# A change to a kernel

A Trainium2 kernel in raw Bass. Each change is traced through the code before it is run; then its result is given, and at the end why.

## The inputs

From the reference program:

~~~python
D_MODEL = 1024
BATCH = 1
SEQ = 512
DEPTH = 2
GRID_W = 64
CTX_LEN = 256
N_MIXERS = 3
HEAD_DIM = 64
ROPE_BASE = 10000.0
ROPE_PAIRS_PER_AXIS = HEAD_DIM // 4
Q_BLOCK = 128
NORM_EPS = 1e-6
NEG_INF = -1e30
DIFF_HEADS = D_MODEL // (2 * HEAD_DIM)
NA_HEADS = D_MODEL // HEAD_DIM
NA_KH_MAX = 8
NA_KW = 16
SWA_HEADS = D_MODEL // HEAD_DIM
SWA_KV_HEADS = SWA_HEADS // 4
SWA_WINDOW = 128
D_FF = 2816
CONV_W = 3
N_LAYERS_A = (DEPTH + N_MIXERS - 1) // N_MIXERS
N_LAYERS_B = (DEPTH + N_MIXERS - 2) // N_MIXERS
N_LAYERS_C = (DEPTH + N_MIXERS - 3) // N_MIXERS
DEPTH_2 = 1
CHUNK = 64
F_TINY = 1e-30
DN_HEADS = 4
DN_DK = 128
DN_DV = 128
DN_QK = DN_HEADS * DN_DK
DN_V = DN_HEADS * DN_DV
CONV_K = 3
HG_HEADS = 4
HG_DK = 128
HG_DV = 128
HG_K = HG_HEADS * HG_DK
HG_V = HG_HEADS * HG_DV
N_GROUPS = 4
EXPERTS_PER_GROUP = 8
N_EXPERTS = N_GROUPS * EXPERTS_PER_GROUP
TOP_K_IN_GROUP = 2
D_EXPERT = D_MODEL // 2
MOE_BLOCK = 128
N_IN = sum(IN_SIZES)
F32 = jnp.float32
def setup_inputs(seed=0):
    out = dict(first_inputs(seed))
    for name, value in second_inputs(seed + 1).items():
        if name != "x":
            out[name + "_2"] = value
    return out
def setup_inputs(seed=0):
    import zlib
    import numpy as np
    out = dict(_drawn_inputs(seed))
    spreads = {}
    factors = {'ffn_conv_b': 2.927,
     'ctx_2': 6.583,
     'c_ctx_2': 8.0,
     'b_ada_2': 2.958,
     'g_mix_2': 7.435,
     'g_ffn_2': 4.584,
     'g_final_2': 7.38,
     'dn_norm_g_2': 8.0,
     'hg_norm_g_2': 8.0,
     'b_router_grp_2': 37.717,
     'b_router_exp_2': 43.872}
    for name, (base, spread) in spreads.items():
        noise = np.random.default_rng([zlib.crc32(name.encode()), seed]).standard_normal(out[name].shape)
        drawn = base * np.exp(spread * noise) if base else spread * noise
        out[name] = jnp.asarray(drawn.astype(out[name].dtype))
    for name, factor in factors.items():
        out[name] = (out[name] * factor).astype(out[name].dtype)
    return out
~~~

## The kernel

This version passes the check below. Parts that the changes do not touch are left out, as marked.

~~~python
from contextlib import ExitStack, contextmanager
import concourse.bass as bass
import numpy as np
from concourse import mybir
from concourse.alu_op_type import AluOpType as ALU
ACT = mybir.ActivationFunctionType
F32 = mybir.dt.float32
FR = mybir.dt.float32r
U32 = mybir.dt.uint32
I32 = mybir.dt.int32
AX_X = mybir.AxisListType.X
P = 128
D = 1024
KD = D // P
TX, TC = 512, 256
TT = TX + TC
NTX, NTC = TX // P, TC // P
NT = NTX + NTC
GRID_W = 64
GRID_H = TX // GRID_W
HD = 64
# ... lines 22 to 27 left out
KH = 8
NSLOT = 14
HEADS = 4
DNQKV = 3 * HEADS * P
C_Z_DN = DNQKV
C_BA = C_Z_DN + HEADS * P
C_HQ = C_BA + 16
C_HF = C_HQ + HEADS * P
# ... lines 36 to 39 left out
LEVELS = 7
# ... lines 41 to 48 left out
TILES, TILE, TILE_RING = 6, 2048, 13
# ... lines 50 to 82 left out
ADA_FIRST = 2 * KD
# ... lines 84 to 145 left out
    def sem(self, name):
        self.n += 1
        self.fresh.append(self.nc.alloc_semaphore(f"{name}_{self.n}"))
        return self.fresh[-1]
    def sb(self, ctx, name, shape, dt=F32):
        self.n += 1
        t = ctx.enter_context(self.nc.sbuf_tensor(f"{name}_{self.n}", shape, dt))
        self.place[t.name] = self.nc.sbuf_base - 4 * int(np.prod(shape[1:]))
        return t
    def lo(self, t):
        self.n += 1
        return self.nc.alloc_sbuf_tensor_at(f"lo_{self.n}", list(t.shape), FR, offset=self.place[t.name])
# ... lines 158 to 166 left out
    def ps(self, ctx, name, shape, dt=F32):
# ... lines 168 to 179 left out
    def block(self, last=False):
# ... lines 181 to 196 left out
def lo_of(engine, lo, value, hi):
    return engine.tensor_tensor(lo, value, hi.bitcast(F32), ALU.subtract)
def ada(K, w, vecs, x, also, pair):
    nc = K.nc
    G = 256
# ... lines 202 to 296 left out
        self.K, self.ring, self.weights, self.segments = K, ring, weights, segments
# ... lines 298 to 372 left out
    def __init__(self, K, ctx, tok, totals, weight=None, room=None, extra=0):
        self.K, self.tok, self.totals, self.weight, self.extra = K, tok, totals, weight, extra
# ... lines 375 to 381 left out
        self.squared, self.summed, self.early, self.late, self.inverted, self.rooted = (
            K.sem("sq_" + n) for n in ("squared", "summed", "early", "late", "inverted", "rooted"))
# ... lines 384 to 387 left out
        last = nc.scalar.activation(self.sums[:, 0:self.tok] if n == 0 else self.room[n % 2][0], x, ACT.Square)
# ... lines 389 to 397 left out
        last = nc.vector.tensor_tensor(sums, sums, self.room[n % 2][0], ALU.add)
# ... lines 399 to 409 left out
        last = total(0, self.sums, self.tok + self.extra)
# ... lines 411 to 414 left out
        last = total(512, final[0], self.tok)
# ... lines 416 to 420 left out
        n, own = (self.tok + self.extra) // P, self.tok // P
# ... lines 422 to 431 left out
        last = nc.vector.reciprocal(inv[:, 0:n], ms[:, 0:n])
# ... lines 433 to 451 left out
    def __init__(self, K, ctx, weight, scale_at, shift_at, ctx_tokens, by_column=False, column=None, before=None, later=False):
        self.K, self.weight, self.scale_at, self.shift_at = K, weight, scale_at, shift_at
        self.by_column, self.column, self.before = by_column, column or (lambda t: t), before
        self.T = TT if ctx_tokens else TX
        spans = ((0, 0, TX), (1, TX, TT)) if ctx_tokens else ((0, 0, TX),)
# ... lines 457 to 459 left out
        self.hi = K.sb(ctx, "normed_hi", [P, KD, self.T], FR)
        self.lo = K.lo(self.h)
        self.parts = (self.hi, self.lo)
# ... lines 463 to 490 left out
        c, spans = self.units[u]
# ... lines 492 to 499 left out
        c, spans = self.units[u]
# ... lines 501 to 522 left out
        self.K, self.sources = K, sources
# ... lines 524 to 562 left out
def columns_of(w, first, size):
    wv = w.rearrange("(c p) n -> p c n", p=P)
    return [wv[:, :, first + u * size:first + (u + 1) * size] for u in range(2)]
# ... lines 566 to 568 left out
    parts = ((0, TX), (TX, TT)) if tok == TT else ((0, tok),)
# ... lines 570 to 618 left out
        self.K, self.slots = K, slots
        self.raw, self.hi, self.lo = (tiles[0].raw + tiles[1].raw, tiles[0].hi + tiles[1].hi, tiles[0].lo + tiles[1].lo)
# ... lines 621 to 647 left out
    def multiply(self, pe, acc, chunks, ready, right, parts, between=None):
# ... lines 649 to 666 left out
def normed_features(K, first, w, columns, tok, evac, pair, extra, wrap, following=None, aside=None, room=None, also=()):
    nc = K.nc
    wv = w.rearrange("(c p) n -> p c n", p=P)
    parts = ((0, TX), (TX, TT)) if tok == TT else ((0, tok),)
# ... lines 671 to 731 left out
class Rope:
    def __init__(self, K, ctx, qk):
        self.K, self.qk = K, qk
# ... lines 735 to 743 left out
        part = self.qk[:, n, 0:TX]
        pool.wait_ge(self.full, n + 1)
        self.K.nc.gpsimd.tensor_tensor(part, part, self.cos, ALU.mult).then_inc(self.cosed, 1)
    def vector(self, dve, n):
        acc, part, tt = self.acc[:, n % 2, :], self.qk[:, n, 0:TX], self.K.nc.vector.tensor_tensor
# ... lines 749 to 753 left out
def turned_rows(K, h, w, col0, n_cols, tiles, dst, early, aside, qk):
    nc = K.nc
    G = 256
# ... lines 757 to 818 left out
def token_rows(K, h, w, col0, n_cols, tiles, dst, early, also):
    nc = K.nc
    G = 256
# ... lines 822 to 869 left out
def residual(K, src, w, gate_at, tok, early, extra, following=None):
    nc = K.nc
    wv = w.rearrange("(c p) n -> p c n", p=P)
    parts = ((0, TX), (TX, TT)) if tok == TT else ((0, tok),)
    with ExitStack() as ctx:
        hi = K.sb(ctx, "res_hi", [P, KD, tok], FR)
        lo = K.lo(src)
# ... lines 877 to 925 left out
def ffn(K, first, w_up, w_down, counts, taps, bias, gate_at, tok, aside, urgent, both, following, context=None, after=None):
# ... lines 927 to 929 left out
    parts = ((0, 0, TX), (1, TX, TT)) if tok == TT else ((0, 0, tok),)
# ... lines 931 to 938 left out
    with ExitStack() as ctx:
        side = Aside(K, ctx, *aside)
        own = K.sb(ctx, "up_w", [P, KD, 2, P])
# ... lines 942 to 1042 left out
        def _(act):
# ... lines 1044 to 1049 left out
            def pair(n0, v0, it, more):
# ... lines 1051 to 1088 left out
        def _(dve):
# ... lines 1090 to 1095 left out
            def square_context(c):
                part, sums = K.x[:, c, TX:TT], squares.sums[:, TX:TT]
# ... lines 1098 to 1110 left out
            for p, n0, count, v0 in pieces:
                def gates(it, u):
# ... lines 1113 to 1168 left out
def head_norm(K, src, chunks, tok, dst, a, eps, gain, sums=None):
    nc = K.nc
    parts = ((0, TX), (TX, TT)) if tok == TT else ((0, tok),)
# ... lines 1172 to 1241 left out
def differential(K, q, k, v, o, rs, following):
# ... lines 1243 to 1246 left out
    with ExitStack() as ctx:
# ... lines 1248 to 1250 left out
        inv, part = (K.sb(ctx, n, [P, 2]) for n in ("inv", "part"))
# ... lines 1252 to 1267 left out
        def _(pe):
            def scores(g):
# ... lines 1270 to 1273 left out
                low, high = (q[64 * j:64 * j + 64, hh, qt * P:(qt + 1) * P] for j in range(2))
# ... lines 1275 to 1380 left out
def neighbourhood(K, q, k, v, o, bias, bias_rows, following):
# ... lines 1382 to 1386 left out
    with ExitStack() as ctx:
# ... lines 1388 to 1412 left out
        def _(pe):
            def scores(g):
# ... lines 1415 to 1418 left out
                low, high = (q[64 * j:64 * j + 64, hh, qt * P:(qt + 1) * P] for j in range(2))
# ... lines 1420 to 1538 left out
def first_block(K, io):
    nc = K.nc
    for i in range(2):
        kind = "a" if i == 0 else "b"
        tok = TT if i == 0 else TX
        K.mod = K.mods[:, i]
        w, wo = io[kind + "_wqkv"][0], io[kind + "_wo"][0]
        with ExitStack() as ctx:
            v = K.sb(ctx, "v", [P, NT, D])
            if i == 0:
                pair = Ahead(K, ctx, "feat", [P, KD, P], *columns_of(w, 0, P), room=v)
# ... lines 1550 to 1557 left out
            with ExitStack() as proj:
                h = Normed(K, proj, f"norm_mix{i}", 8, 0, True, later=(i == 1))
                value_columns = columns_of(w, 2 * D, 256)
                if i == 0:
                    ahead = Ahead(K, proj, "tok", [P, KD, 256], *value_columns)
# ... lines 1563 to 1570 left out
                else:
# ... lines 1572 to 1576 left out
                    ahead = Ahead(K, proj, "tok", [P, KD, 256], *value_columns)
# ... lines 1578 to 1580 left out
            if i == 0:
                rs = K.sb(ctx, "rs", [P, 2, NT, KD])
                ahead = Ahead(K, ctx, "res", [P, KD, P], *columns_of(wo, 0, P))
                differential(K, q, k, v, o, rs, ahead)
                head_norm(K, o, KD, tok, o, 1.0 / P, EPS, [K.subln[:]] * KD, rs[:, 0])
            else:
                ahead = Ahead(K, ctx, "res", [P, KD, P], *columns_of(wo, 0, P))
# ... lines 1588 to 1591 left out
        with ExitStack() as ctx:
            h = Normed(K, ctx, f"norm_ffn{i}", 32, 24, i == 0)
            following = io["b_wqkv"][0] if i == 0 else io["w_in_2"][0]
            pair = K.next_pair("feat", *columns_of(following, 0, P))
# ... lines 1596 to 1602 left out
def dn_inputs(K, first, w, dst, beta, g, masks, pair):
    nc = K.nc
    wv = w.rearrange("(c p) n -> p c n", p=P)
    parts = ((0, TX), (TX, TT))
# ... lines 1607 to 1611 left out
    with ExitStack() as ctx:
        own = Ahead(K, ctx, "dni", [P, KD, P], None, None)
# ... lines 1614 to 1647 left out
        def _(pe):
# ... lines 1649 to 1652 left out
            def wide(n, between={}):
                ring.begin(pe, n)
                for c in range(KD):
                    for a, b in parts:
                        last = products(nc, acc[:, n % ACCS, a:b], ring.weights(n, c), right(c, a, b), c == 0, c == KD - 1)
                    if c in between:
                        stretch(between[c])
                last.then_inc(ring.acc_full[n % ACCS], 1)
            def gates():
# ... lines 1662 to 1839 left out
def deltanet(K, qkv, beta, g, o, following):
    nc = K.nc
    NS = 2 * NT
    UNITS, HALF = LEVELS * 2, NT // 2
# ... lines 1844 to 1847 left out
    strict = K.const("strict").rearrange("p (d i) -> p d i", d=2).bitcast(U32)
# ... lines 1849 to 1853 left out
    with ExitStack() as ctx:
# ... lines 1855 to 1868 left out
        B = K.ps(ctx, "dn_banks", [P, 8, 512])
# ... lines 1870 to 1884 left out
        def column(t, it, s):
            d, c = divmod(s, NT)
            return t[:, c, it + d * HEADS:it + d * HEADS + 1]
# ... lines 1888 to 1899 left out
        def _(pool):
            nc.gpsimd.memset(zero[:], 0.0).then_inc(zero_ready, 1)
            for it in range(HEADS):
                pool.wait_ge(a_built, it + 1)
                for n in range(1, LEVELS):
                    for q in range(2):
                        own = slice(HALF * q, HALF * (q + 1))
# ... lines 1907 to 1911 left out
                    if n == 2:
                        pool.wait_ge(small, it + 1)
                        pool.wait_ge(tm_out, (it + 1) * BANKS)
                        for d in range(2):
                            own = slice(d * NT, (d + 1) * NT)
                            nc.gpsimd.tensor_tensor(bk[:, own], columns(beta, it, d), ecol[:, own], ALU.mult)
                    if n in (2, 3):
                        d = n - 2
                        own = slice(d * NT, (d + 1) * NT)
# ... lines 1921 to 1925 left out
                    if n in (5, 6):
                        own = slice((n - 5) * NT, (n - 4) * NT)
# ... lines 1928 to 1931 left out
        def _(pe):
# ... lines 1933 to 1940 left out
            for it in range(HEADS):
# ... lines 1942 to 2006 left out
                def less_state(st):
                    for d in range(2):
                        s = d * NT + steps_of(d)[st]
                        pe.wait_ge(s_done[d], it * (NT - 1) + st)
                        nc.tensor.matmul(B[:, 3 + d, 0:P], wT[:, s, :], S[:, d, st % 2, :], start=False, stop=True).then_inc(vn_ready[d], 1)
# ... lines 2012 to 2015 left out
                for st in range(NT):
# ... lines 2017 to 2020 left out
                    for d in range(2):
                        s = d * NT + steps_of(d)[st]
                        pe.wait_ge(vn_out[d], it * NT + st + 1)
                        if st < NT - 1:
                            nc.tensor.matmul(B[:, 5 + d, 0:P], Kd[:, s, :], vn[:, d, st % 2, :], start=True, stop=True).then_inc(ds_ready[d], 1)
# ... lines 2026 to 2036 left out
        def _(act):
            def take_turned(it, r):
                act.wait_ge(tm_ready, it * BANKS + r + 1)
                nc.scalar.copy(kv[:, bank(r), :], spare).then_inc(tm_out, 1)
            def ones(it, t, done):
# ... lines 2042 to 2044 left out
                nc.scalar.copy(t, ident.unsqueeze(1).broadcast_to([P, NS, P])).then_inc(done, 1)
            for it in range(HEADS):
# ... lines 2047 to 2063 left out
                for n in range(2, UNITS):
                    lev, q = divmod(n, 2)
                    own = slice(HALF * q, HALF * (q + 1))
# ... lines 2067 to 2070 left out
                    nc.scalar.copy(Pm[:, own, :],
                                   B[:, q, 0:HALF * P].rearrange("p (s i) -> p s i", i=P)).then_inc(p_out, 1)
                for st in range(NT):
                    for d in range(2):
                        act.wait_ge(vn_ready[d], it * NT + st + 1)
                        nc.scalar.copy(vn[:, d, st % 2, :], B[:, 3 + d, 0:P]).then_inc(vn_out[d], 1)
# ... lines 2077 to 2080 left out
        def _(dve):
            for it in range(HEADS):
# ... lines 2083 to 2094 left out
                for d in range(2):
                    own = slice(d * NT, (d + 1) * NT)
# ... lines 2097 to 2099 left out
                for d in range(2):
                    own = slice(d * NT, (d + 1) * NT)
# ... lines 2102 to 2107 left out
                for q in range(2):
                    own = slice(HALF * q, HALF * (q + 1))
# ... lines 2110 to 2114 left out
                for n in range(UNITS):
# ... lines 2116 to 2118 left out
                    if lev == 0:
                        dve.wait_ge(p_ready, it * UNITS + n + 1)
                        nc.vector.tensor_tensor(t, t, paired(B[:, q, 0:HALF * P], lev), ALU.subtract).then_inc(t_done, 1)
                        nc.vector.tensor_tensor(u, u, paired(AL[:, 0, lo:hi, :].rearrange("p s i -> p (s i)"), lev),
                                                ALU.subtract).then_inc(u_done, 1)
                    else:
                        if lev < LEVELS - 1:
                            dve.wait_ge(x_ready, it * (TURNS - 2) + n - 1)
                            nc.vector.tensor_tensor(t, t, paired(B[:, 2 + q, 0:HALF * P], lev), ALU.subtract).then_inc(t_done, 1)
                        dve.wait_ge(y_ready, it * TURNS + n - 1)
                        nc.vector.tensor_tensor(u, u, paired(B[:, 4 + q, 0:HALF * P], lev), ALU.subtract).then_inc(u_done, 1)
# ... lines 2130 to 2138 left out
                def outputs(st):
                    for d in range(2):
                        c = steps_of(d)[st]
                        if c < NTX:
                            dve.wait_ge(o_ready[d], it * NTX + st - NTC + 1)
                            part = o[:, it, c * P:(c + 1) * P]
                            if st < NTC + NTX // 2:
                                nc.vector.tensor_copy(part, B[:, d, 0:P]).then_inc(o_out[d], 1)
                            else:
                                nc.vector.tensor_tensor(part, part, B[:, d, 0:P], ALU.add).then_inc(o_out[d], 1)
                for st in range(NT):
                    if st == NTC + NTX // 2:
                        dve.drain()
                    for d in range(2):
                        s = d * NT + steps_of(d)[st]
                        if st < NT - 1:
                            dve.wait_ge(ds_ready[d], it * (NT - 1) + st + 1)
                            if st == 0:
                                nc.vector.tensor_copy(S[:, d, 1, :], B[:, 5 + d, 0:P]).then_inc(s_done[d], 1)
                            else:
                                nc.vector.scalar_tensor_tensor(
                                    S[:, d, 1 - st % 2, :], S[:, d, st % 2, :], egc[:, s, last_of(d):last_of(d) + 1],
                                    B[:, 5 + d, 0:P], ALU.mult, ALU.add).then_inc(s_done[d], 1)
                    outputs(st)
def gated_rows(K, h, w, fi, kk, early):
    nc = K.nc
    G, GATES, GROUPS = 256, 4, 6
    wv = w.rearrange("(c p) n -> p c n", p=P)
    unit = float(2.0 ** LN_SHIFT)
    with ExitStack() as ctx:
        wt, wh, wl = early.raw, early.hi, early.lo
        lb, oml = K.lb, K.sb(ctx, "oml", [P, HEADS * P])
        low = [fi[:, :, (GATES + u) * G:(GATES + u + 1) * G] for u in range(2)]
# ... lines 2172 to 2179 stand in the diff
        def bounds(t, g):
            return t[:, g % 2 * G:(g % 2 + 1) * G].unsqueeze(1).broadcast_to([P, NT, G])
        @block.sync
        def _(sp):
            for g in range(2, GROUPS):
                sp.wait_ge(acc_full[NT - 1], g - 1)
                sp.dma_start(wt[g % 2][:], wv[:, :, C_HF + g * G:C_HF + (g + 1) * G]).then_inc(w_full[g % 2], 16)
        @block.tensor
        def _(pe):
            for g in range(GROUPS):
                if g >= 2:
                    pe.wait_ge(w_split[g % 2], g // 2)
                for t in range(NT):
                    if g >= 1:
                        pe.wait_ge(acc_free[t], g)
                    for c in range(KD):
                        last = products(nc, acc[:, t, 0:G], [a[:, c, t * P:(t + 1) * P] for a in h],
# ... lines 2197 to 2199 left out
        def _(act):
            act.wait_ge(zeroed, 1)
            nc.scalar.activation(lb[:], lb[:], ACT.Exp).then_inc(ones, 1)
            for g in range(GROUPS):
                for t in range(NT):
                    act.wait_ge(acc_full[t], g + 1)
                    if g < GATES:
                        nc.scalar.activation(kk[:, t, columns(g)], acc[:, t, 0:G], ACT.Sigmoid, scale=-1.0)
                        nc.scalar.activation(fi[:, t, columns(g)], acc[:, t, 0:G], ACT.Sigmoid).then_inc(acc_free[t], 1)
                    else:
                        if t == 0:
                            act.wait_ge(unshifted, g - 1)
                        nc.scalar.copy(fi[:, t, columns(g)], acc[:, t, 0:G]).then_inc(acc_free[t], 1)
                if g < GATES:
                    act.drain()
                    act.sem_inc(sig, 1)
                if 1 <= g <= GATES:
                    act.wait_ge(shifted, g)
                    nc.scalar.activation(fi[:, :, columns(g - 1)], fi[:, :, columns(g - 1)], ACT.Ln).then_inc(logs, 1)
        @block.vector
        def _(dve):
            def split(g):
# ... lines 2222 to 2225 left out
                lo_of(nc.vector, wl[u][:], wt[u][:], wh[u][:]).then_inc(w_split[u], 1)
            nc.vector.tensor_tensor(lb[:], K.lb, K.lb, ALU.subtract).then_inc(zeroed, 1)
            dve.wait_ge(ones, 1)
# ... lines 2229 to 2233 left out
            dve.drain()
            nc.vector.tensor_scalar(oml[:], lb[:], -1.0, 1.0, ALU.mult, ALU.add)
            dve.drain()
            dve.sem_inc(bound, 1)
            def unshift(g):
# ... lines 2239 to 2244 stand in the diff
                if g + 2 < GROUPS:
                    split(g + 2)
                if g >= 1:
                    unshift(g - 1)
                nc.vector.tensor_tensor(f, f, bounds(oml, g), ALU.mult)
                dve.drain()
                nc.vector.tensor_tensor(f, f, bounds(lb, g), ALU.add)
                dve.drain()
                nc.vector.tensor_scalar(f, f, F_TINY, None, ALU.max)
                dve.drain()
                nc.vector.tensor_scalar(low[g % 2], f, 2.0 ** -40, unit, ALU.is_lt, ALU.mult)
# ... lines 2256 to 2261 stand in the diff
            pool.wait_ge(bound, 1)
            for g in range(GATES):
# ... lines 2264 to 2269 stand in the diff
def half_of(t, s, second):
    return t.rearrange("p (b g t) -> p b g t", g=2, t=s)[:, :, second, :]
def hgrn(K, q, fi, kk, o, tables, next_columns):
    nc = K.nc
    NS = 2 * NT
    UNITS = 1 + LEVELS
    EARLY = 4
    PASSES = 2 * NTX
    ident = K.const("ident")
    strict = K.const("strict").rearrange("p (d i) -> p d i", d=2)
    masks = K.folded.bitcast(U32)
    with ExitStack() as ctx:
        ekd, kd = (K.sb(ctx, "hg_" + n, [P, NS, P]) for n in ("ekd", "kd"))
# ... lines 2283 to 2286 left out
        E = [K.sb(ctx, "hg_" + n, [P, EARLY * 2 * TX + P]) for n in ("early", "late")]
        egl = K.sb(ctx, "hg_egl", [P, 2, NTC])
        kl, ql = (K.sb(ctx, "hg_" + n, [P, 2, TX]) for n in ("kl", "ql"))
        S = ekd[:].rearrange("p (d t) i -> p d t i", d=2)
        decays = [e[:, 0:EARLY * 2 * TX].rearrange("p (n d x) -> p n d x", n=EARLY, d=2) for e in E]
        egc = decays[1][:, EARLY - 1]
        B = K.ps(ctx, "hg_banks", [P, 8, 512])
        span = lambda lo, n: B[:, lo:lo + n, :].rearrange("p b n -> p (b n)").rearrange("p (s i) -> p s i", i=P)
        sums, ekd_ready, weighed, kt_ready, k_summed, ctx_ready, ctx_out = (
            K.sem("hg_" + n) for n in ("sums", "ekd", "weighed", "kt", "k_summed", "ctx", "ctx_out"))
        e_full, e_out, kl_ready, ql_ready, a_ready, a_out = (
            K.sem("hg_" + n) for n in ("e_full", "e_out", "kl", "ql", "att", "att_out"))
        ds_ready, states, qe_ready, o_ready, o_out = (K.sem("hg_" + n) for n in ("ds", "states", "qe", "o", "o_out"))
        spans = K.sb(ctx, "spans", [P, 2, (LEVELS + 1) * P])
        spans_full = [K.sem("hg_spans") for _ in range(2)]
# ... lines 2302 to 2307 stand in the diff
        @block.sync
        def _(sp):
            for part in range(2):
                own = slice(part * EARLY * P, (part + 1) * EARLY * P)
                sp.dma_start(spans[:, :, own], tables[:, :, own]).then_inc(spans_full[part], 16)
# ... lines 2313 to 2318 stand in the diff
                                        ALU.mult).then_inc(weighed, 1)
                pool.wait_ge(e_out, it * 2 * PASSES + 2 * PASSES)
                for d in range(2):
                    nc.gpsimd.tensor_tensor(qe[:, d], q[:, it, :], egc[:, d, :], ALU.mult).then_inc(qe_ready, 1)
        @block.tensor
        def _(pe):
            def exponents(it, part, u):
                n = 2 * PASSES * it + PASSES * part + u
# ... lines 2327 to 2334 stand in the diff
                pe.wait_ge(ql_ready, it * LEVELS + lev + 1)
                if u >= 2:
                    pe.wait_ge(a_out, it * UNITS + u - 1)
                for c in range(NTX):
                    cols = slice(c * P, (c + 1) * P)
# ... lines 2340 to 2350 stand in the diff
                        last = nc.tensor.transpose(span(3, 2)[:, d * NTX + c, :], column(kk, c, it + d * HEADS), ident)
                last.then_inc(kt_ready, 1)
                if it >= 1:
                    pe.wait_ge(o_out, it)
                for d in range(2):
                    for c in range(NTC):
                        last = nc.tensor.matmul(B[:, 5, (d * NTC + c) * P:(d * NTC + c + 1) * P], column(fi, NTX + c, it + d * HEADS),
# ... lines 2358 to 2367 stand in the diff
                    last = nc.tensor.matmul(B[:, 3, cols], ks[:, cols], q[:, it, cols], start=True, stop=True)
                last.then_inc(a_ready, 1)
                for u in range(2):
                    exponents(it, 1, u)
                pe.wait_ge(weighed, it * 2 + 2)
                for s in range(NS):
                    last = nc.tensor.matmul(span(0, 3)[:, s, :], kd[:, s, :], column(fi, s % NT, it + 2 * HEADS), start=True, stop=True)
                last.then_inc(ds_ready, 1)
                for lev in range(EARLY):
                    level(it, lev)
                    if lev < EARLY - 1:
                        for u in range(2):
# ... lines 2380 to 2385 stand in the diff
                pe.wait_ge(a_out, it * UNITS + UNITS)
                pe.wait_ge(states, it + 1)
                pe.wait_ge(qe_ready, it * 2 + 2)
                pe.wait_ge(ctx_out, it + 1)
                for c in range(NTX):
                    cols = slice(c * P, (c + 1) * P)
                    nc.tensor.matmul(B[:, 5, cols], column(fi, c, it + 2 * HEADS), att[:, c, :], start=True, stop=False)
                    for d in range(2):
                        last = nc.tensor.matmul(B[:, 5, cols], S[:, d, steps_of(d).index(c), :], qe[:, d, cols],
# ... lines 2395 to 2397 left out
        def _(act):
            def decay(it, part, u):
                n = 2 * PASSES * it + PASSES * part + u
                d, c = divmod(u, NTX)
                act.wait_ge(e_full, n + 1)
                nc.scalar.activation(decays[part][:, :, d, c * P:(c + 1) * P],
                                     B[:, 6 + n % 2, :].rearrange("p (n i) -> p n i", i=P), ACT.Exp).then_inc(e_out, 1)
            for it in range(HEADS):
                act.wait_ge(sums, it + 1)
                nc.scalar.activation(ekd[:], span(0, 3), ACT.Exp).then_inc(ekd_ready, 1)
                act.wait_ge(ctx_ready, it + 1)
                for d in range(2):
                    totals = B[:, 5, d * NTC * P:(d + 1) * NTC * P].rearrange("p (c i) -> p c i", i=P)[:, :, last_of(d)]
                    nc.scalar.activation(egl[:, d, :], totals, ACT.Exp)
                act.drain()
                act.sem_inc(ctx_out, 1)
# ... lines 2414 to 2419 stand in the diff
                    for u in range(PASSES):
                        decay(it + 1, 0, u)
                else:
                    following.high(act)
                act.wait_ge(o_ready, it + 1)
                nc.scalar.copy(o[:, it, :].rearrange("p (r c) -> p c r", r=GRID_H),
                               B[:, 5, :].rearrange("p (c r) -> p c r", r=GRID_H)).then_inc(o_out, 1)
        @block.vector
        def _(dve):
            def keep(it, u):
                dve.wait_ge(a_ready, it * UNITS + u + 1)
# ... lines 2431 to 2436 stand in the diff
                dve.drain()
                nc.vector.tensor_tensor(ks[:], kT[:, 0:TX], B[:, 4, :], ALU.add).then_inc(k_summed, 1)
                dve.wait_ge(ekd_ready, it + 1)
                nc.vector.tensor_tensor(kd[:, NT:NS, :], kk[:, :, (it + HEADS) * P:(it + HEADS + 1) * P], ekd[:, NT:NS, :],
                                        ALU.mult).then_inc(weighed, 1)
                for lev in range(LEVELS):
                    part, s = lev // EARLY, 1 << lev
                    at_e = lev % EARLY * 2 * TX
                    dve.wait_ge(e_out, 2 * PASSES * it + PASSES * (part + 1))
                    if lev >= 2:
                        dve.wait_ge(a_ready, it * UNITS + lev)
                    nc.vector.tensor_tensor(kl[:, lev % 2, :].rearrange("p (b h t) -> p b h t", h=2, t=s), gather(kT, 0, TX, TX, s),
                                            gather(E[part], at_e, TX, TX, s), ALU.mult).then_inc(kl_ready, 1)
                    for second in range(2):
                        mine = E[part][:, at_e + (1 - second) * TX:at_e + (1 - second) * TX + TX]
                        last = nc.vector.tensor_tensor(half_of(ql[:, lev % 2, :], s, second), half_of(q[:, it, :], s, second),
                                                       half_of(mine, s, second), ALU.mult)
                    last.then_inc(ql_ready, 1)
                    if lev == 0:
                        dve.wait_ge(a_ready, it * UNITS + 1)
                        nc.vector.tensor_tensor(att[:], B[:, 3, :].rearrange("p (c i) -> p c i", i=P),
                                                ident.unsqueeze(1).broadcast_to([P, NTX, P]), ALU.mult).then_inc(a_out, 1)
# ... lines 2459 to 2464 stand in the diff
                        for d in range(2):
                            nc.vector.tensor_copy(S[:, d, 1, :], span(0, 3)[:, d * NT + steps_of(d)[0], :])
                            nc.vector.memset(S[:, d, 0, :], 0.0)
                        dve.drain()
                        for st in range(1, NT - 1):
                            for d in range(2):
# ... lines 2471 to 2473 left out
                                nc.vector.scalar_tensor_tensor(S[:, d, st + 1, :], S[:, d, st, :], fade,
                                                               span(0, 3)[:, d * NT + c, :], ALU.mult, ALU.add)
# ... lines 2476 to 2480 left out
def gate_columns(w_in, n):
    gv = w_in[:, C_GATE:C_GATE + 2 * D].rearrange("(c p) (s n) -> p c s n", p=P, s=2)
    return [gv[:, :, s, n * P:(n + 1) * P] for s in range(2)]
def merge(K, h, w_in, o, z, hi, lo, gates, wb, w_dn, w_hg, gain, m, following):
    nc = K.nc
    bv = [w.rearrange("(c p) n -> p c n", p=P) for w in (w_dn, w_hg)]
    wide = lambda t, n: t[:, n, :].rearrange("p (s c n) -> p s c n", s=2, c=HEADS)
# ... lines 2488 to 2492 left out
    with ExitStack() as ctx:
        sig = K.sb(ctx, "gate_sig", [P, 2, 2, TX])
# ... lines 2495 to 2506 left out
        gate_done, branch_done, sig_full, multiplied, out = (
            K.sem("mrg_" + n) for n in ("gate_done", "branch_done", "sig", "multiplied", "out"))
# ... lines 2509 to 2585 left out
        def _(act):
            def hi_gate(n):
                act.wait_ge(g_full[n % 2], n // 2 * 32)
                nc.scalar.copy(wgh[n % 2][:], wg[n % 2][:]).then_inc(g_hi[n % 2], 1)
            def hi_branch(n):
                act.wait_ge(b_full[n % 2], n // 2 * 32 + 32)
                nc.scalar.copy(wbh[n % 2], wb[n % 2]).then_inc(b_hi[n % 2], 1)
            def sigmoid(n):
# ... lines 2594 to 2596 left out
                nc.scalar.activation(sig[:, n % 2], acc[:, n % 2, 0:2, :], ACT.Sigmoid).then_inc(sig_full, 1)
# ... lines 2598 to 2607 left out
            for n in range(chunks):
                act.wait_ge(scaled, n + 1)
                nc.scalar.copy(hi[:, n, :], z[:, n, :]).then_inc(hi_done, 1)
# ... lines 2611 to 2619 left out
        def _(dve):
            def low_gate(n):
                dve.wait_ge(g_hi[n % 2], n // 2)
                lo_of(nc.vector, wgl[n % 2][:], wg[n % 2][:], wgh[n % 2][:]).then_inc(g_low[n % 2], 1)
            def low_branch(n):
                dve.wait_ge(b_hi[n % 2], n // 2 + 1)
                lo_of(nc.vector, wbl[n % 2], wb[n % 2], wbh[n % 2]).then_inc(b_low[n % 2], 1)
# ... lines 2627 to 2631 left out
            def low(n):
                dve.wait_ge(hi_done, n + 1)
                lo_of(nc.vector, lo[:, n, :], z[:, n, :], hi[:, n, :]).then_inc(ready, 1)
            def combine(n):
                dve.wait_ge(sig_full, n + 1)
                dve.wait_ge(branch_done, n + 1)
                nc.vector.tensor_tensor(sig[:, n % 2], sig[:, n % 2], acc[:, n % 2, 2:4, :], ALU.mult).then_inc(multiplied, 1)
                dve.wait_ge(multiplied, n + 1)
                nc.vector.tensor_tensor(m[:, n, :], sig[:, n % 2, 0, :], sig[:, n % 2, 1, :], ALU.add).then_inc(out, 1)
# ... lines 2641 to 2652 left out
            lo_of(nc.vector, root_lo[:], rstd[:], root_hi[:]).then_inc(split, 1)
# ... lines 2654 to 2667 left out
def moe(K, h, w_router, w_experts, x_rows, y_rows, gate, dest, filled, blocks, raw, sc, tokens, weight):
    nc = K.nc
    ident = K.const("ident")
    low = [K.lo(t) for t in raw]
    with ExitStack() as ctx:
        w_full, logits, shifted, exps, shifted2, exps2, assigned, counts, be_ready, bp_ready, dest_ready, turned, rows_out, routed = (
            K.sem("rt_" + n) for n in ("w", "logits", "shifted", "exps", "shifted2", "exps2", "assigned", "counts", "be", "bp",
# ... lines 2675 to 2707 left out
            xh, xl = ([K.sb(ex, f"exp_x{n}{u}", [P, KD, MB], FR) for u in range(2)] for n in ("hi", "lo"))
# ... lines 2709 to 2801 left out
        def _(pe):
            ones = K.const("ones")
            before = K.const("strict")[:, 0:P]
# ... lines 2805 to 3035 left out
        def _(act):
# ... lines 3037 to 3067 left out
            for t in range(NTX):
                act.wait_ge(turned, NTX + t + 1)
                nc.scalar.copy(tokens[:, t, :], tp[:, t % 2, :]).then_inc(rows_out, 1)
            act.wait_ge(turned, 2 * NTX + 1)
            nc.scalar.copy(weight[:], tp[:, 0, :]).then_inc(rows_out, 1)
# ... lines 3073 to 3112 left out
        def _(dve):
            def lo_tile(b, e, j):
                dve.wait_ge(tile_hi[j], b + 1)
                lo_of(nc.vector, low[tile(e, j)][:], raw[tile(e, j)][:], hi[slot(e, j)][:]).then_inc(tile_lo[j], 1)
            def lo_tokens(b, u):
                dve.wait_ge(x_hi, b + 1)
                lo_of(nc.vector, xl[u][:], xt[:, :, 0:MB], xh[u][:]).then_inc(x_split, 1)
# ... lines 3120 to 3123 left out
            def lo_hidden(b):
                dve.wait_ge(h_hi, b + 1)
                lo_of(nc.vector, hl[:], ht[:], hh[:]).then_inc(h_split, 1)
# ... lines 3127 to 3158 left out
def finish(K, gate, dest, y_rows, tokens, weight, out):
    nc = K.nc
    ident, gain = K.const("ident"), K.vec("g_final")
    with ExitStack() as ctx:
# ... lines 3163 to 3173 left out
        low, high = slice(0, KD // 2), slice(KD // 2, KD)
        block = ctx.enter_context(K.block(last=True))
        def own(t):
            return slice(t * P, (t + 1) * P)
# ... lines 3178 to 3210 left out
        def _(dve):
# ... lines 3212 to 3225 left out
            def take(t):
                dve.wait_ge(turned, t + 1)
                nc.vector.tensor_tensor(K.x[:, high, own(t)], scaled[:, t, high, :],
                                        gain[:, high].unsqueeze(2).broadcast_to([P, KD // 2, P]), ALU.mult).then_inc(out_high, 1)
# ... lines 3230 to 3254 left out
        def _(sp):
            for t in range(NTX):
                sp.wait_ge(out_low, t + 1)
                sp.wait_ge(out_high, t + 1)
                sp.dma_start(out.rearrange("(c p) t -> p c t", p=P)[:, :, own(t)], K.x[:, :, own(t)]).then_inc(stored, 16)
            sp.wait_ge(stored, 16 * NTX)
def second_block(K, io, pair, out):
    nc = K.nc
    w_in = io["w_in_2"][0]
    K.mod = K.mods[:, 2]
    normed = lambda ctx, *how, **more: Normed(K, ctx, "norm_mix2", 8, 0, *how, **more)
    second_root = lambda t: NT + t if t < NTX else t
    with ExitStack() as ctx:
        o = K.sb(ctx, "branches", [P, 2 * HEADS, TX])
        masks = K.sb(ctx, "level", [P, LEVELS * P + HEADS * P + 2 * P])
        K.folded = masks[:, 0:LEVELS * P].rearrange("p (n i) -> p n i", n=LEVELS)
        K.lb = masks[:, LEVELS * P:LEVELS * P + HEADS * P]
        K.incl = masks[:, LEVELS * P + HEADS * P:]
        odn, ohg = o[:, 0:HEADS, :], o[:, HEADS:2 * HEADS, :]
        with ExitStack() as dn:
            qkv = K.sb(dn, "dn_qkv", [P, 3 * HEADS, TT])
            beta, g = (K.sb(dn, n, [P, NT, 8]) for n in ("dn_beta", "dn_g"))
            with ExitStack() as proj:
                h = normed(proj, True, before="norm_out", column=lambda t: NT + NTX + t if t < NTX else t)
                dn_inputs(K, h, w_in, qkv, beta, g, (masks[:], io["level"]), pair)
            pair = K.next_pair("feat", *columns_of(w_in, C_HQ, P))
            deltanet(K, qkv, beta, g, odn, pair)
        with ExitStack() as hg:
            fi = K.sb(hg, "hg_fi", [P, NT, 3 * HEADS * P])
            q = K.sb(hg, "hg_qs", [P, HEADS, TX])
            kk = K.sb(hg, "hg_kk", [P, NT, 2 * HEADS * P])
            with ExitStack() as proj:
                h = normed(proj, True, True, column=second_root, later=True)
                ahead = Ahead(K, proj, "gr", [P, KD, 256], *columns_of(w_in, C_HF, 256))
                extra = Ahead(K, proj, "feat", [P, KD, P], None, None, room=fi)
                normed_features(K, h, w_in, [C_HQ + c * P for c in range(HEADS)], TX,
                                lambda n, sums: nc.scalar.activation(q[:, at(n), :], sums, ACT.Silu), pair, extra, 4, ahead)
                gated_rows(K, h.parts, w_in, fi, kk, ahead)
            pair = hgrn(K, q, fi, kk, ohg, io["spans"], columns_of(w_in, C_Z_DN, P))
        h = normed(ctx, False, column=second_root)
        hi, lo = K.sb(ctx, "branches_hi", [P, 2 * HEADS, TX], FR), K.lo(o)
        z = m = K.sb(ctx, "z", [P, 2 * HEADS, TX])
        room = K.sb(ctx, "res_room", [P, 4, KD * P])
        with ExitStack() as mg:
            gates = Ahead(K, mg, "gate", [P, KD, 2, P], *(tuple(gate_columns(w_in, n)) for n in range(2)))
            wb = K.sb(mg, "branch_w", [P, 4, 2 * HEADS * P])
            extra = Ahead(K, mg, "feat", [P, KD, P], None, None, room=wb)
            normed_features(K, h, w_in, [at_z + c * P for at_z in (C_Z_DN, C_Z_HG) for c in range(HEADS)], TX,
                            lambda n, sums: nc.scalar.activation(z[:, at(n), :], sums, ACT.Silu), pair, extra, 4, gates)
            ahead = Ahead(K, ctx, "res", [P, KD, P], *columns_of(io["w_out_2"][0], 0, P), room=room)
            merge(K, h.parts, w_in, o, z, hi, lo, gates, wb, io["w_br_dn_2"][0], io["w_br_hg_2"][0],
                  [K.vec("dn_norm")] * HEADS + [K.vec("hg_norm")] * HEADS, m, ahead)
        extra = Ahead(K, ctx, "res", [P, KD, P], None, None)
        residual(K, m, io["w_out_2"][0], 16, TX, ahead, extra)
    with ExitStack() as ctx:
# ... lines 3310 to 3313 left out
        with ExitStack() as rt:
            blocks = K.sb(rt, "blocks", [1, NOVER + 1], I32)
            filled = K.sb(rt, "filled", [P, NE], U32)
            raw = [K.sb(rt, f"exp_raw{r}", [P, TILE]) for r in range(TILE_RING)]
# ... lines 3318 to 3322 left out
def program(nc, io, out):
    with ExitStack() as whole:
        K = Core(nc)
        K.x = K.sb(whole, "x", [P, KD, TT])
        K.consts = K.sb(whole, "consts", [P, N_CONST])
        K.vecs = K.sb(whole, "vecs", [P, N_VEC])
        K.rows = K.sb(whole, "rows", [P, N_ROW])
        K.cond = K.sb(whole, "cond", [P, 4 * KD])
        K.mods = K.sb(whole, "mods", [P, 3, 2, 48])
        K.roots = K.sb(whole, "roots", [P, NT + 2 * NTX])
        K.c_rows = io["c_rows"]
        K.subln = K.sb(whole, "subln", [P, 1])
        K.x_rows = nc.dram_tensor("x_rows", (NSL, D), F32, kind="Internal").ap()
        K.y_rows = nc.dram_tensor("y_rows", (NSL, D), F32, kind="Internal").ap()
        K.x_zeroed = nc.alloc_semaphore("x_rows_zeroed")
        pair = first_block(K, io)
        second_block(K, io, pair, out)
def layout(inputs):
# ... lines 3341 to 3360 left out
    wide = np.concatenate([f["b_rpb"][0], np.zeros((D // HD, 2 * KH - 1, 1), np.float32)], 2)
# ... lines 3362 to 3385 left out
def kernel(**inputs):
# ... lines 3387 to 3390 left out
    io = {k: nc.dram_tensor(f"in_{k}", a.shape, mybir.dt.from_np(a.dtype), kind="ExternalInput").ap()
# ... lines 3392 to 3396 left out
~~~

## The check

Each version is built for the chip and then run in the instruction-level simulator with its race detector on. The run must end, and the outputs must be finite and agree with the reference within bounds. A version can fail by a data race, a semaphore race, a deadlock, NaN or inf, wrong values, a read of memory that it has not written, or a refusal by the build. The simulator fills memory that was never written with NaN and refuses most reads of bytes that still belong to an earlier tile.

## Change 1, to the kernel above

~~~diff
--- before.py
+++ after.py
@@ -2172,8 +2172,8 @@
         acc = K.ps(ctx, "gr_acc", [P, NT, 512])
         w_full, w_hi, w_split = ([K.sem("gr_" + n) for _ in range(2)] for n in ("w_full", "w_hi", "w_split"))
         acc_full, acc_free = ([K.sem("gr_" + n) for _ in range(NT)] for n in ("acc_full", "acc_free"))
-        zeroed, ones, bound, sig, shifted, logs, unshifted = (
-            K.sem("gr_" + n) for n in ("zeroed", "ones", "bound", "sig", "shifted", "logs", "unshifted"))
+        zeroed, ones, bound, sig, shifted, logs, unshifted, gates_hi = (
+            K.sem("gr_" + n) for n in ("zeroed", "ones", "bound", "sig", "shifted", "logs", "unshifted", "gates_hi"))
         block = ctx.enter_context(K.block())
         def columns(g):
             return slice(g * G, (g + 1) * G)
@@ -2239,6 +2239,12 @@
                 dve.wait_ge(logs, g + 1)
                 nc.vector.scalar_tensor_tensor(fi[:, :, columns(g)], low[g % 2], -LN_SHIFT * float(np.log(2.0)) / unit,
                                                fi[:, :, columns(g)], ALU.mult, ALU.add).then_inc(unshifted, 1)
+            def split_gates():
+                raw, hi, lo = gate_parts(K, fi, 0)
+                dve.wait_ge(unshifted, HEADS * P // G + 1)
+                nc.vector.tensor_copy(hi, raw).then_inc(gates_hi, 1)
+                dve.wait_ge(gates_hi, 1)
+                lo_of(nc.vector, lo, raw, hi)
             for g in range(GATES):
                 f = fi[:, :, columns(g)]
                 dve.wait_ge(sig, g + 1)
@@ -2256,6 +2262,7 @@
                 dve.drain()
                 nc.vector.scalar_tensor_tensor(f, low[g % 2], 1.0, f, ALU.add, ALU.mult).then_inc(shifted, 1)
             unshift(GATES - 1)
+            split_gates()
             dve.drain()
         @block.gpsimd
         def _(pool):
@@ -2264,6 +2271,10 @@
                 pool.wait_ge(sig, g + 1)
                 nc.gpsimd.tensor_tensor(kk[:, :, columns(g)], kk[:, :, columns(g)], bounds(oml, g), ALU.mult)
             pool.drain()
+def gate_parts(K, fi, it):
+    wide = lambda t: t[:, 0:NTX, 0:2 * HEADS * P].rearrange("p t (d h n) -> p t d h n", d=2, h=HEADS)[:, :, :, it, :]
+    own = K.lo(K.x)[:, it % 2 * NTX:(it % 2 + 1) * NTX, TX:TT].rearrange("p t (d n) -> p t d n", d=2)
+    return wide(fi), own, wide(K.lo(fi))
 def gather(t, at, size, stride, s):
     spread = t[:, at:at + 2 * (stride + s)].rearrange("p (h x) -> p h x", h=2)[:, :, 0:size]
     return spread.rearrange("p h (b g t) -> p h b g t", g=2, t=s)[:, :, :, 0, :].rearrange("p h b t -> p b h t")
@@ -2302,6 +2313,10 @@
         top, size, free = nc.sbuf_top, 4 * KD * P, K.place[spans.name]
         following = Ahead(K, None, "feat", [P, KD, P], *next_columns, places=((top - 2 * size, top - size), (free, free + size)))
         incl = K.incl.rearrange("p (d i) -> p d i", d=2)
+        before = K.sb(ctx, "hg_strict", [P, 2, P], FR)
+        before_ready, spans_ready, gates_hi, gates_lo = (K.sem("hg_" + n) for n in ("strict", "spans_ready", "gates_hi", "gates_lo"))
+        parts = [gate_parts(K, fi, it) for it in range(HEADS)]
+        masks_fr = K.lo(spans)
         block = ctx.enter_context(K.block())
         def column(t, c, h):
             return t[:, c, h * P:(h + 1) * P]
@@ -2313,6 +2328,10 @@
             following.load(sp)
         @block.gpsimd
         def _(pool):
+            for part in range(2):
+                own = slice(part * EARLY * P, (part + 1) * EARLY * P)
+                pool.wait_ge(spans_full[part], 16)
+                nc.gpsimd.tensor_copy(masks_fr[:, :, own], spans[:, :, own]).then_inc(spans_ready, 1)
             for it in range(HEADS):
                 pool.wait_ge(ekd_ready, it + 1)
                 nc.gpsimd.tensor_tensor(kd[:, 0:NT, :], kk[:, :, it * P:(it + 1) * P], ekd[:, 0:NT, :],
@@ -2327,8 +2346,15 @@
                 d, c = divmod(u, NTX)
                 if n >= 2:
                     pe.wait_ge(e_out, n - 1)
-                nc.tensor.matmul(B[:, 6 + n % 2, :], column(fi, c, it + d * HEADS),
-                                 spans[:, d, part * EARLY * P:(part + 1) * EARLY * P], start=True, stop=True).then_inc(e_full, 1)
+                _, hi, lo = parts[it]
+                table = masks_fr[:, d, part * EARLY * P:(part + 1) * EARLY * P]
+                nc.tensor.matmul(B[:, 6 + n % 2, :], hi[:, c, d, :], table, start=True, stop=False)
+                nc.tensor.matmul(B[:, 6 + n % 2, :], lo[:, c, d, :], table, start=False, stop=True).then_inc(e_full, 1)
+            def latent_sums(it, d, lo, hi):
+                out = span(0, 3)[:, d * NT + lo:d * NT + hi, :]
+                _, high, low = parts[it]
+                nc.tensor.matmul(out, before[:, 1 - d, :], high[:, lo:hi, d, :], start=True, stop=False)
+                nc.tensor.matmul(out, before[:, 1 - d, :], low[:, lo:hi, d, :], start=False, stop=True)
             def level(it, lev):
                 u = 1 + lev
                 pe.wait_ge(kl_ready, it * LEVELS + lev + 1)
@@ -2340,11 +2366,16 @@
                     last = nc.tensor.matmul(B[:, 3 + u % 2, cols], kl[:, lev % 2, cols], ql[:, lev % 2, cols], start=True, stop=True)
                 last.then_inc(a_ready, 1)
             for it in range(HEADS):
+                if it == 0:
+                    pe.wait_ge(before_ready, 1)
+                else:
+                    pe.wait_ge(gates_lo, it)
                 for d in range(2):
-                    for lo, hi in ((0, 4), (4, 6)) if d == 0 else ((0, 2), (2, 6)):
-                        h = it + d * HEADS
-                        last = nc.tensor.matmul(span(0, 3)[:, d * NT + lo:d * NT + hi, :], strict[:, 1 - d, :],
-                                                fi[:, lo:hi, h * P:(h + 1) * P], start=True, stop=True)
+                    for lo, hi in ((0, NTX),) if d == 0 else ((0, 2), (2, NTX)):
+                        latent_sums(it, d, lo, hi)
+                    h = it + d * HEADS
+                    last = nc.tensor.matmul(span(0, 3)[:, d * NT + NTX:(d + 1) * NT, :], strict[:, 1 - d, :],
+                                            fi[:, NTX:NT, h * P:(h + 1) * P], start=True, stop=True)
                 last.then_inc(sums, 1)
                 for d in range(2):
                     for c in range(NTX):
@@ -2358,10 +2389,10 @@
                                                 incl[:, d, :], start=True, stop=True)
                 last.then_inc(ctx_ready, 1)
                 if it == 0:
-                    pe.wait_ge(spans_full[0], 16)
+                    pe.wait_ge(spans_ready, 1)
                     for u in range(PASSES):
                         exponents(0, 0, u)
-                    pe.wait_ge(spans_full[1], 16)
+                    pe.wait_ge(spans_ready, 2)
                 pe.wait_ge(k_summed, it + 1)
                 for c in range(NTX):
                     cols = slice(c * P, (c + 1) * P)
@@ -2380,6 +2411,7 @@
                             exponents(it, 1, 2 + 2 * lev + u)
                 for lev, some in ((4, range(0, 3)), (5, range(3, 6)), (6, range(6, 8))):
                     if it + 1 < HEADS:
+                        pe.wait_ge(gates_lo, it + 1)
                         for u in some:
                             exponents(it + 1, 0, u)
                     level(it, lev)
@@ -2414,6 +2446,9 @@
                 if it == 0:
                     for u in range(PASSES):
                         decay(0, 0, u)
+                if it + 1 < HEADS:
+                    act.wait_ge(e_full, 2 * PASSES * it + PASSES)
+                    nc.scalar.copy(parts[it + 1][1], parts[it + 1][0]).then_inc(gates_hi, 1)
                 for u in range(PASSES):
                     decay(it, 1, u)
                 if it + 1 < HEADS:
@@ -2431,6 +2466,7 @@
                 dve.wait_ge(a_out, it * UNITS + u)
                 nc.vector.copy_predicated(att[:], masks[:, u - 1, :].unsqueeze(1).broadcast_to([P, NTX, P]),
                                           B[:, 3 + u % 2, :].rearrange("p (c i) -> p c i", i=P)).then_inc(a_out, 1)
+            nc.vector.tensor_copy(before[:], strict).then_inc(before_ready, 1)
             for it in range(HEADS):
                 dve.wait_ge(kt_ready, it + 1)
                 nc.vector.tensor_copy(kT[:, 0:2 * TX], B[:, 3:5, :].rearrange("p b n -> p (b n)"))
@@ -2459,6 +2495,10 @@
                         dve.drain()
                     else:
                         keep(it, lev)
+                    if lev == 1 and it + 1 < HEADS:
+                        raw, high, low = parts[it + 1]
+                        dve.wait_ge(gates_hi, it + 1)
+                        lo_of(nc.vector, low, raw, high).then_inc(gates_lo, 1)
                     if lev == EARLY:
                         dve.wait_ge(ds_ready, it + 1)
                         dve.wait_ge(ctx_out, it + 1)
~~~

### Trace

1. The diff, hunk by hunk.
 - `gated_rows`: new semaphore `gates_hi`.
 - `split_gates` on Vector: copy `raw` to `hi`, wait, subtract into `lo`; called after `unshift(GATES - 1)`.
 - New `gate_parts`: raw and lo are views of `fi` (lo through `K.lo(fi)`), and hi is a view of `K.lo(K.x)` at columns TX:TT.
 - `hgrn`: tile `before` [P,2,P] FR, four semaphores, `parts`, and `masks_fr = K.lo(spans)`.
 - Pool: two in-place copies spans -> masks_fr, `spans_ready`.
 - PE: `exponents` becomes two matmuls, `latent_sums` is new, and the sums loop is split at NTX.
 - PE waits: `before_ready`, `gates_lo`, `spans_ready`.
 - Act: copy of gates into hi for it+1. Vector: `before` copy, and lo for it+1 at lev 1.

2. Shapes. NTX=4, NTC=2, NT=6, HEADS=4, P=128. `fi` is [P,6,1536]. `wide` takes t 0:4 and columns 0:1024 as (d=2,h=4,n=128), and at head it gives [P,4,2,128]. `own`: `K.lo(K.x)` is [P,8,768]; chunks it%2*4 to +4, columns 512:768 as (2,128), giving [P,4,2,128]. The shapes agree. Column (d*4+it)*128 matches `column(fi, c, it + d * HEADS)`.

3. Is `K.place` right for K.x and fi? `sb` stores `sbuf_base - 4*prod(shape[1:])` for every tile, so `K.lo` gives the same address. K.x was allocated with `K.sb`. The alias covers the same bytes as FR.

4. Is K.x[:, :, TX:TT] live at this point? In the second block, `normed(proj, True, True, ...)` reads the context columns before `gated_rows`. The later `h = normed(ctx, False, column=second_root)` has T=TX, so it reads columns 0:512 only. `residual(K, m, ..., TX, ...)` is also TX. The MoE uses NTX tiles of tokens, and `finish` reads `K.x[:, :, own(t)]` for t<NTX. Context columns are dead after the normed copy. `Normed` with later=True may read x, but the projections run from `h.parts`, and `gated_rows` comes after its blocks. Closed as far as the printed lines show.

5. Does `split_gates` wait on a reachable count? `unshifted` is incremented once per `unshift(g)`, g=0..3, total 4. The wait is `HEADS * P // G + 1` = 512//256+1 = 3. Raw for head 0 covers columns 0:128 (group 0) and 512:640 (group 2). `unshift(2)` gives count 3. Vector increments come in the order 0,1,2,3, so 3 covers groups 0 and 2. The wait stands after `unshift(3)` was issued, so it is met.

6. Is `gates_hi` then waited correctly? One increment, wait 1, then `lo = raw - hi`, written onto raw's own bytes. Elementwise in place with the same pattern, so each element is read before it is written. `dve.drain()` follows, and the block end separates it from `hgrn`. The copy to hi writes FR, which rounds. Both SBUF inputs span all partitions, so they start in one quadrant. Pattern rank: partition, t 4, d 2, n 128: four dims including partition, within the ISA's 4-D layout.

7. Does anyone else read or write head 0's columns during this? Act's Ln for group g ends before `logs` g+1, which `unshift` waits on. Act's `copy` into fi for g=4,5 writes columns 1024:1536, outside raw; it waits on `unshifted` g-1, i.e. 3 and 4. `low[u]` is fi columns 1024:1536 and is not touched by the split.

8. `fi` is now lo for head 0 in tiles 0:4. Who still reads fi as the full gate? Context sums use `fi[:, NTX:NT, ...]` and `column(fi, NTX + c, ...)`: tiles 4 and 5, which are not split. Values use `it + 2*HEADS`, columns 1024 upward. `exponents` uses parts. Sums for t<4 use parts. The remaining read is covered.

9. Operand legality. PE: `before` FR with `high[:, lo:hi, d, :]` FR, from `K.lo`. `lo` is `wide(K.lo(fi))`, FR. `masks_fr` FR. Both operands are FR in each product. Context sum uses `strict` F32 with fi F32: both F32. The `products` helper already uses FR. Rounding: `before` is written by `tensor_copy` to an FR tile; `masks_fr` by Pool's `tensor_copy` to FR. The masks are 0/1 tables, exact when rounded. Does a mixed F32/FR exist? No.

10. PSUM banks. `span(0,3)` is banks 0-2, 12 slices, 4 per bank. d=0: slices 0:4 in bank 0 (512 columns), context at 4:6 in bank 1. d=1: lo,hi (0,2) gives slices 6:8, bank 1; (2,4) gives 8:10, bank 2; context 10:12, bank 2. Each output stays in one bank. Groups in one bank are sequential: for bank 1, context d=0 starts with start=True and completes alone, then 6:8 start, accumulate. For bank 2, the 8:10 pair closes before 10:12 starts. `first_mm` clears only bits, so data of closed groups stays. `exponents`: bank 6+n%2, start then accumulate, no group in between.

11. Does `last.then_inc(sums, 1)` cover the d=1 work? The last matmul is the context one for d=1; MATMULs complete in program order by the Trainium skill's page on TensorE. `last` is defined in the loop. For it=0 the wait `before_ready` 1 covers `before`; parts[0] was made in the earlier block.

12. Order for it+1: Act `scalar.copy(parts[1][1], parts[1][0])` at it=0 waits `e_full` ≥ 2*8*0+8 = 8. hi slot for it+1 is (it+1)%2. Previous reader of that slot is head it-1: its last `exponents(it-1,1,7)` is e_full 16*it. At it=1, the wait is e_full ≥ 24, beyond 16. The sums of head it-1 were earlier on PE. WAR closed. Raw at it+1 is untouched fi; its readers before are none for t<4.
 Is the wait reachable? e_full 8 at it=0 requires exponents(0,0,*), issued before k_summed; decay(0,0,u) has run. At it=1, 24 = exponents(1,0,*) issued during it=0's levels. Reachable.

13. Vector at lev 1 waits `gates_hi` it+1, then lo -> `gates_lo`. In place on fi head it+1. Act's read of raw is over by gates_hi. PE waits `gates_lo` it+1 before exponents(it+1,0,u). Does the chain cycle? Act's copy comes before decay(it,1,u), and Vector's lev 1 needs a_ready it*8+2, which PE issues in level 0 after `exponents(it,1,0..1)`. Those wait e_out n-1. For it=0: n=8 needs e_out 7, n=9 needs 8: from decay(0,0). Act's copy needs e_full 8 only. PE lev 4 waits gates_lo, needing Vector lev 1's keep: a_ready 2, available. At it=1, Act's copy waits e_full 24, already present. No cycle.

14. Semaphores with shared increments: `spans_ready` is incremented by Pool only, in order; PE waits 1 and 2. Pool's first copy waits spans_full[0] 16. Part 0 is columns 0:512 of [P,2,1024], part 1 is 512:1024. Pool in-place copy F32->FR on identical patterns. Does the second DMA touch part 0's bytes? No. Does count 2 prove part 0? PE already waited 1.

15. Does the Pool copy delay anything or race with `following`? Its place reuses `free` = spans' bytes: size = 16384 bytes, while spans holds 2*1024*4 = 8192. It starts at spans' place and `free + size` extends past. `following` has its second pair of tiles from (free, free+size) on, 32 KiB total. spans is allocated last before the change; now `before` is allocated by `K.sb` directly after spans, at free+8192 to free+9216. That is inside the first following tile at `free`, 16384 bytes.

16. When does `following` write there? The places are ((top-2*size, top-size), (free, free+size)). If the pairs are (raw0, raw1), (hi..)... `following.load(sp)` is in `@block.sync`, after the loads of spans. size = 4*KD*P = 4096 bytes: KD=8, P=128, so 4*1024 = 4096, which corrects step 15. Then (free, free+4096) and (free+4096, free+8192): exactly the 8192 bytes of spans. `before` at free+8192 is not touched by it. The load has no guard and writes only the pair at the top; the copy to hi in `following.high(act)` goes to spans' bytes, and it must follow the last exponents reading spans.

17. Do the top places collide with `before`? top-2*size to top is 8192 bytes from the top. `before` adds 1024 bytes. Total: x 24576, fi 36864, q 8192, kk 24576, branches 16384, masks 5632, ekd+kd 12288, E 2*16896=33792, kl+ql 8192, spans 8192, and kT, ks, att, qe and consts unseen. x to spans sum to 178688; kT about 5 KiB, ks 2, att 2, qe 4 KiB bring about 192 KB, consts unprinted. The total cannot be formed; 1 KiB growth is small.

18. `following.high(act)` writes spans' bytes, which PE reads as masks_fr: last reader is `exponents(3,1,7)`, with e_full 64. Act waits for e_full in `decay` before that; each exponents still increments e_full once, on its second matmul. Counts are unchanged.

19. Vector `before` copy reads `strict` F32 [P,2,P], const; shapes match. `latent_sums` reads before[:, 1-d], as strict did. Precision: hi+lo of the gate against exact 0/1 masks keeps the accuracy of the passing split. Log gates as low as ln(1e-30) = -69 split to hi and lo well.
 WAR on banks 0-2 at it+1: sums for it+1 follow o-phase waits on `states`, as before. `pe.wait_ge(gates_lo, it)` is extra. Is `e_full` on Act ordered against sums hi? Reads of head it hi in sums precede its exponents(it,1,*).

20. Slot WAR again at it=0: copy to slot 1 has no reader. At it=2: copy of head 3 to slot 1, last reader head 1's exponents (e_full 32); wait is 40. Closed.

21. Forecast: nothing found fails. The riskiest new access is Act's write to the hi slot in K.x's context columns, closed by `act.wait_ge(e_full, 2 * PASSES * it + PASSES)`; next is the in-place lo on fi, closed by `gates_hi` and `gates_lo`. Left over is the unseen space total. A pass is expected.

Verdict before the run: it passes the check (chance of passing: 77 in 100).

### Result

The version read memory that it had not written, or went out of bounds.

~~~text
RuntimeError: Attempt to read data for sbuf tensor lo_865_18688 (id: 305) accessed memory that's potentially conflicting with
  - lo_815_18647 (line 157, 
~~~

## Trying a fix

The refused read goes through alias `lo_865`, over bytes owned by `lo_815`; line 157 is the allocation in `K.lo`, and the message is cut after it. Change 1's `gate_parts` calls `K.lo(K.x)` and `K.lo(fi)` anew on each call. `split_gates` writes head 0's hi and lo through one pair; `parts` in `hgrn` makes another, through which `latent_sums(0, ...)` reads bytes its aliases never wrote. The equal place in each call fits the numbers, likely the `K.lo(K.x)` pair, since `high` is read first. Both pairs have the slip. The repair must carry the written views into `hgrn`; keeping the tuple on `K` does so. Heads 1 to 3 are written and read through one tuple each, and `masks_fr` through one alias, so these need no mending.

~~~diff
--- before.py
+++ after.py
@@ -2241,5 +2241,5 @@
                                                fi[:, :, columns(g)], ALU.mult, ALU.add).then_inc(unshifted, 1)
             def split_gates():
-                raw, hi, lo = gate_parts(K, fi, 0)
+                raw, hi, lo = K.first_gates = gate_parts(K, fi, 0)
                 dve.wait_ge(unshifted, HEADS * P // G + 1)
                 nc.vector.tensor_copy(hi, raw).then_inc(gates_hi, 1)
@@ -2316,5 +2316,5 @@
         before = K.sb(ctx, "hg_strict", [P, 2, P], FR)
         before_ready, spans_ready, gates_hi, gates_lo = (K.sem("hg_" + n) for n in ("strict", "spans_ready", "gates_hi", "gates_lo"))
-        parts = [gate_parts(K, fi, it) for it in range(HEADS)]
+        parts = [K.first_gates] + [gate_parts(K, fi, it) for it in range(1, HEADS)]
         masks_fr = K.lo(spans)
         block = ctx.enter_context(K.block())
~~~

Head 0's sums and exponents now read through the same aliases that `split_gates` wrote, for both hi and lo. No byte, address, wait or count changes, and two aliases fewer are made. Later heads overwrite the hi slots through their own aliases before reading them. The remaining risk is a fault that the early stop hid: a race in the later heads, or the accuracy of the two-part gates. A pass is likely. Chance of passing: 84 in 100.

The patched version passed the check.

The run confirms that the read in `hgrn` needed the handles that `split_gates` wrote through, and that no second fault was hidden; the patched version was not run on a chip. Addresses, instructions and waits are unchanged, so the patch only quiets the check, and it gives up nothing of the change. That the "equal place in each call fits the numbers" rests partly on left-out lines between the calls.

## Why change 1 failed

The rule is the check's own: most reads of bytes that still belong to an earlier tile are refused. `K.lo` makes a new tensor handle at each call, and to this check each handle is a tile of its own. Before the change `hgrn` read the gates through `fi` itself.

By the code both handles have one offset and the bytes were written before the block ended, so only the checker objects; a chip was not run.

The trace in hindsight. Step 11 is the false one: "parts[0] was made in the earlier block". The bytes were, but the handles were not, since `hgrn` rebuilds `parts`. Step 3 had settled aliasing with "The alias covers the same bytes as FR", taking an equal address for enough, and step 8's "`exponents` uses parts. Sums for t<4 use parts." never asked under which name head 0 was written. Comparing `raw, hi, lo = gate_parts(K, fi, 0)` with the list in `hgrn` showed two sets of names, and for head 0 no write under the second, since Act and Vector write only `parts[it + 1]`. The patched version keeps one set for head 0.

Step 17 miscounts the masks: 7·128 + 512 + 256 = 1664 words is 6656 bytes, not 5632, so its partial sum is 179712, not 178688. Step 15's 16384 was corrected in step 16. The semaphore counts in steps 12, 13 and 20 recount correctly.

To carry over. When a change passes data through an alias helper such as `K.lo`, within a function or between two, check that the reader uses the very handle that was written; a second call at the same offset is another tensor to this checker.
